# A change to a kernel

A Trainium2 kernel in raw Bass. Each change is traced through the code before it is run; then its result is given, and at the end why.

## The inputs

From the reference program:

~~~python
D_MODEL = 1024
BATCH = 1
SEQ = 512
DEPTH = 1
HEAD_DIM = 64
NSA_HEADS = 8
NSA_KV = 2
SWA_HEADS = 8
SWA_KV = 1
CMP_STRIDE = 16
CMP_LEN = 2 * CMP_STRIDE
CMP_HIDDEN = 256
SEL_LEN = 64
SEL_TOPN = 16
SEL_LOCAL = 2
NSA_WINDOW = 512
SWA_WINDOW = 128
Q_BLOCK = 128
D_FF = 2816
ROPE_THETA = 10000.0
RMS_EPS = 1e-6
FFN_HALF = 0.5
NEG_INF = -1e30
FORCE = 1e9
NSA_Q_W = NSA_HEADS * HEAD_DIM
NSA_KV_W = NSA_KV * HEAD_DIM
NSA_GATE_W = 3 * NSA_HEADS
SWA_Q_W = SWA_HEADS * HEAD_DIM
SWA_KV_W = SWA_KV * HEAD_DIM
IN_WIDTHS = (NSA_Q_W, NSA_KV_W, NSA_KV_W, NSA_KV_W, NSA_KV_W, NSA_KV_W, NSA_KV_W, NSA_GATE_W,
             SWA_Q_W, SWA_KV_W, SWA_KV_W, D_MODEL, D_MODEL)
MIX_WIDTH = D_MODEL
HG_WIDTH = MIX_WIDTH // 2
HG_HEADS = 4
HG_DK = HG_WIDTH // HG_HEADS
HG_CHUNK = 64
S5_WIDTH = MIX_WIDTH - HG_WIDTH
S5_GROUP = 16
S5_GROUPS = S5_WIDTH // S5_GROUP
S5_STATE = 64
IN_WIDTH = 4 * HG_WIDTH + S5_WIDTH
PEER_HEADS = 8
PEER_NKEYS = 128
PEER_TOPK = 16
PEER_QDIM = 256
def setup_inputs(seed=0):
    out = dict(first_inputs(seed))
    for name, value in second_inputs(seed + 1).items():
        if name != "x":
            out[name + "_2"] = value
    return out
def setup_inputs(seed=0):
    import zlib
    import numpy as np
    out = dict(_drawn_inputs(seed))
    spreads = {}
    factors = {'norm_ffn1': 5.092,
     'norm_mix': 8.0,
     'cmp_pe_k': 8.0,
     'cmp_pe_v': 10.223,
     'swa_sinks': 42.266,
     'norm_ffn2': 5.856,
     'ada_b_2': 5.795,
     'norm_mix_w_2': 8.0,
     'norm_ffn_w_2': 49.72,
     'hg_lower_bounds_2': 8.0,
     'hg_gnorm_w_2': 24.949,
     's5_a_re_2': 64.0,
     's5_a_im_2': 26.144,
     's5_log_dt_2': 31.584,
     's5_b_re_2': 35.992,
     's5_b_im_2': 34.72,
     's5_c_re_2': 37.264,
     's5_c_im_2': 32.512,
     's5_glu_w_2': 6.06,
     's5_glu_b_2': 64.0,
     'final_norm_w_2': 8.407}
    for name, (base, spread) in spreads.items():
        noise = np.random.default_rng([zlib.crc32(name.encode()), seed]).standard_normal(out[name].shape)
        drawn = base * np.exp(spread * noise) if base else spread * noise
        out[name] = jnp.asarray(drawn.astype(out[name].dtype))
    for name, factor in factors.items():
        out[name] = (out[name] * factor).astype(out[name].dtype)
    return out
~~~

## The kernel

This version passes the check below. Parts that the changes do not touch are left out, as marked.

~~~python
from contextlib import ExitStack
import numpy as np
import concourse.bass as bass
from concourse import mybir
F32 = mybir.dt.float32
F32R = mybir.dt.float32r
I32 = mybir.dt.int32
BF16 = mybir.dt.bfloat16
U32 = mybir.dt.uint32
ALU = mybir.AluOpType
ACT = mybir.ActivationFunctionType
AX = mybir.AxisListType
P = 128
T = 512
D = 1024
KD = D // P
FF = 2816
KF = FF // P
HD = 64
QT = T // P
CMP = 31
EPS = 1e-6
FAR = 1e30
SLOTS = 4
PARTS = 2
WIDE = 4
# ... lines 27 to 43 left out
    def __init__(self, ctx, nc, name, base=0):
        self.sem = nc.alloc_semaphore(name)
        self.base = base
        ctx.callback(self.retired.append, self.sem)
    @classmethod
    def clear_retired(cls, nc):
        nc.clear_and_free_semaphores(list(cls.retired))
        cls.retired.clear()
    def at(self, n):
        return self.base + n
    def passed(self, n):
        self.base += n
class Steps:
    def __init__(self, ctx, nc, name):
        self.sem = ctx.enter_context(nc.semaphore(name))
        self.n = 0
    def then(self, eng, ins):
        self.n += 1
        ins.then_inc(self.sem, 1)
        eng.wait_ge(self.sem, self.n)
# ... lines 64 to 75 left out
    def __init__(self, k, ctx, part):
        self.k, self.part = k, part
        self.weights = k.sbuf("ada_weights", [P, 2, D], ctx=ctx)
        self.cond = k.sbuf("cond", [P, D], ctx=ctx)
        self.product = k.sbuf("ada_product", [P, 2], ctx=ctx)
        self.terms = k.sbuf("ada_terms", [P, D], ctx=ctx)
# ... lines 82 to 104 left out
        at = bass.ds(i * 2 + (self.part * ADA_FFN + s), 1)
# ... lines 106 to 117 left out
        self.nc, self.ctx, self.dram = nc, ctx, dram
# ... lines 119 to 122 left out
        self.high = self.sbuf("ring_high", [P, PARTS, KD * P], F32R)
        self.low = self.sbuf("ring_low", [P, PARTS, KD * P], F32R)
        self.total = self.sbuf("squares_total", [P, T])
        self.vecs = self.sbuf("vecs", [P, NVEC])
        self.ident = self.sbuf("ident", [P, P])
        self.ones = self.sbuf("ones", [P, P])
        self.rs = self.sbuf("rs", [P, T])
        self.square = self.rs
        self.mod = self.sbuf("mod", [P, 6 * KD])
        self.ps = ctx.enter_context(nc.psum_tensor("ps", [P, BANKS, T], F32))
        self.dve_steps = Steps(ctx, nc, "dve_steps")
# ... lines 134 to 136 left out
        self.high_ready = [self.new_sem(f"high{p}_ready") for p in range(PARTS)]
        self.low_ready = [self.new_sem(f"low{p}_ready", 2) for p in range(PARTS)]
# ... lines 139 to 148 left out
        self.squares_ready = self.new_sem("squares_ready")
# ... lines 150 to 154 left out
        self.folded_ready = self.new_sem("squares_folded")
        self.sumsq_ready = self.new_sem("sumsq_ready")
        self.mean_ready = self.new_sem("mean_ready")
        self.root_ready = self.new_sem("root_ready")
        self.scaled_ready = self.new_sem("scaled_ready")
        self.rounded_ready = self.new_sem("rounded_ready")
    def sbuf(self, name, shape, dtype=F32, ctx=None):
        self.names[name] = self.names.get(name, 0) + 1
        if self.names[name] > 1:
            name = f"{name}_{self.names[name]}"
        return (ctx or self.ctx).enter_context(self.nc.sbuf_tensor(name, shape, dtype))
# ... lines 166 to 176 left out
    def vec(self, name):
        at, n = VEC[name]
        return self.vecs[:, at:at + n]
class Split:
    def __init__(self, k, ctx, name, tiles):
        self.high = k.sbuf(f"{name}_high", [P, tiles, T], F32R, ctx)
        self.low = k.sbuf(f"{name}_low", [P, tiles, T], F32R, ctx)
class Stream:
    def __init__(self, k, iters, chunks, parts=PARTS):
        self.k, self.iters, self.chunks, self.parts = k, iters, chunks, parts
        assert len(chunks) % SLOTS == 0
        self.then = k.heads.pop(0) if k.heads else []
        self.n = len(chunks)
        self.opened = [0] * BANKS
        for _, groups in chunks:
# ... lines 192 to 198 left out
    def load(self, sp, beside=None):
# ... lines 200 to 242 left out
    def low_chunk(self, pool, i, j):
        k = self.k
        s, p = j % SLOTS, j % self.parts
        pool.wait_ge(k.high_ready[p].sem, i * (self.n // self.parts) + k.high_ready[p].at(j // self.parts + 1))
        pool.tensor_tensor(k.lows[p], k.ring[:, s], k.highs[p].bitcast(F32), ALU.subtract)\
            .then_inc(k.low_ready[p].sem, 1)
    def split_low(self, pool, beside=None):
# ... lines 250 to 260 left out
        for j in range(1, self.n):
            self.low_chunk(pool, self.iters - 1, j)
        if self.then:
# ... lines 264 to 273 stand in the diff
            p = j % self.parts
            pe.wait_ge(k.low_ready[p].sem, i * (self.n // self.parts) + k.low_ready[p].at(j // self.parts + 1))
            for bank, out, parts, opens, closes, before in groups:
                if opens:
                    pe.wait_ge(k.emptied[bank].sem, i * self.opened[bank] + k.emptied[bank].at(seen[bank]))
                    seen[bank] += 1
# ... lines 280 to 285 stand in the diff
                    pe.matmul(out, k.highs[p][:, w], low, start=False, stop=False)
                    last = pe.matmul(out, k.lows[p][:, w], high, start=False, stop=final)
            last.then_inc(k.used[p].sem, 1)
    def wait_products(self, eng, i, j):
        p = j % self.parts
        eng.wait_ge(self.k.used[p].sem, i * (self.n // self.parts) + self.k.used[p].at(j // self.parts + 1))
    def finish(self):
        for s in range(SLOTS):
            self.k.loaded[s].passed(16 * self.n // SLOTS * self.iters)
        for p in range(self.parts):
            for sem in (self.k.high_ready, self.k.low_ready, self.k.used):
                sem[p].passed(self.n // self.parts * self.iters)
# ... lines 298 to 310 left out
def split_tiles(k, source, to, at=0):
    tiles = source.shape[1]
# ... lines 313 to 315 left out
        def _(act):
            for t in range(tiles):
                act.activation(to.high[:, at + t], source[:, t], ACT.Copy).then_inc(rounded.sem, 1)
        @block.vector
        def _(dve):
            for t in range(tiles):
                dve.wait_ge(rounded.sem, rounded.at(t + 1))
                dve.tensor_tensor(to.low[:, at + t], source[:, t], to.high[:, at + t].bitcast(F32), ALU.subtract)
# ... lines 324 to 332 left out
    def __init__(self, k):
        self.k = k
    def sum(self, pe):
        k = self.k
        pe.matmul(k.ps[:, self.BANK], k.ones[:], k.total[:], start=True, stop=True).then_inc(k.sumsq_ready.sem, 1)
# ... lines 338 to 349 left out
    def finish(self):
        for s in (self.k.sumsq_ready, self.k.mean_ready, self.k.root_ready):
            s.passed(1)
def setup(k, gain):
# ... lines 354 to 356 left out
    with ExitStack() as tmp:
        sq = k.sbuf("first_squares", [P, KD, T], ctx=tmp)
        arrived = [Signal(tmp, nc, f"first_tiles{n}") for n in range(KD // 2)]
        vecs_in = Signal(tmp, nc, "vecs_loaded")
        with nc.Block() as block:
# ... lines 362 to 381 left out
            def _(pe):
                for p in range(PARTS):
                    pe.sem_inc(k.used[p].sem, 1)
            @block.vector
            def _(dve):
# ... lines 387 to 393 left out
                for t in range(KD):
                    rest_under(k, dve, t, gain)
                    if t >= 1:
                        dve.wait_ge(k.squares_ready.sem, k.squares_ready.at(t + 1))
                        k.dve_steps.then(dve, dve.tensor_tensor(k.total[:], sq[:, 0] if t == 1 else k.total[:], sq[:, t], ALU.add))
            @block.gpsimd
            def _(pool):
# ... lines 401 to 403 left out
                for p in range(PARTS):
                    pool.sem_inc(k.low_ready[p].sem, 2)
                pool.wait_ge(k.high_ready[0].sem, 1)
                pool.tensor_tensor(k.low[:, 0], k.ring[:, 0], k.high[:, 0].bitcast(F32), ALU.subtract)\
# ... lines 408 to 475 stand in the diff
        @block.sync
        def _(sp):
            if early is not None:
                early.load(sp)
            stream.load(sp)
        @block.gpsimd
        def _(pool):
            stream.split_low(pool)
        @block.scalar
        def _(act):
            def square(i, j):
# ... lines 487 to 491 left out
                if j % per == per - 1:
                    t = j // per
                    act.wait_ge(k.emptied[t].sem, i + k.emptied[t].at(1))
# ... lines 495 to 500 stand in the diff
        def _(pe):
            stream.multiply(pe)
        @block.vector
        def _(dve):
            def add_tiles(i):
                for t in range(4):
                    stream.wait_products(dve, i, t * per + per - 1)
                    by = scale if isinstance(scale, float) else scale[:, bass.ds(i * 4 + t, 1)]
# ... lines 509 to 519 stand in the diff
                add_tiles(i)
    stream.finish()
    k.tile_squared.passed(KD)
# ... lines 523 to 534 stand in the diff
    product = k.sbuf(f"{name}_product", [P, 2, T], ctx=ctx)
    gated_ready, product_ready, high_ready, low_ready, scaled = sig
    root = Root(k)
    if True:
        stream = plain_stream(k, k.dram[f"{name}_gu"], 2 * KF, 4, KD, k.u)
        ada = Ada(k, ctx, part)
        with nc.Block() as block:
            @block.sync
            def _(sp):
                ada.start(sp)
                stream.load(sp, lambda i: ada.load(sp, i))
            @block.gpsimd
            def _(pool):
                stream.split_low(pool)
            @block.tensor
            def _(pe):
                root.sum(pe)
                stream.multiply(pe)
            @block.scalar
            def _(act):
                root.root(act)
                def epilogue(i, j):
                    if j % 2 == 0:
                        t = j // 2
                        act.wait_ge(scaled[t].sem, i * 2 + scaled[t].at(1))
                        act.wait_ge(product_ready[t].sem, i + product_ready[t].at(0))
                        act.activation(gated[:, t], k.ps[:, j], ACT.Silu).then_inc(gated_ready[t].sem, 1)
                def after(i, j):
# ... lines 563 to 570 left out
            def _(dve):
# ... lines 572 to 574 left out
                with dve.Fori(0, stream.iters) as i:
                    for t in range(2):
# ... lines 577 to 591 left out
                        dve.tensor_tensor(one(hid.low, i * 2 + t), product[:, t], one(hid.high, i * 2 + t).bitcast(F32),
                                          ALU.subtract).then_inc(low_ready[t].sem, 1)
# ... lines 594 to 602 left out
def reduce_angle(k, dve, angle, turns, sine, cosine):
# ... lines 604 to 608 left out
    step = lambda ins: k.dve_steps.then(dve, ins)
# ... lines 610 to 615 left out
    step(dve.tensor_scalar(cosine, sine, np.pi / 2, None, ALU.add))
    step(dve.tensor_scalar(turns, cosine, edge, None, ALU.is_gt))
# ... lines 618 to 624 stand in the diff
        def _(sp):
            if beside is not None:
                beside.load(sp)
            stream.load(sp)
        @block.gpsimd
        def _(pool):
            stream.split_low(pool)
        @block.tensor
# ... lines 633 to 639 stand in the diff
                def epilogue(i, j):
                    stream.wait_products(act, i, j)
                    act.activation(one(dst, i * 4 + j), k.ps[:, j], beside.FUNCTIONS[i]).then_inc(k.emptied[j].sem, 1)
                stream.scalar(act, epilogue, unrolled=True)
            @block.vector
            def _(dve):
                beside.coefficients(dve)
        else:
            @block.scalar
# ... lines 649 to 660 stand in the diff
                        if root is not None:
                            ins = dve.tensor_tensor(one(dst, i * 4 + t), k.ps[:, t], k.rs[:], ALU.mult)
# ... lines 663 to 671 stand in the diff
    with ExitStack() as tmp:
        scaled = Signal(tmp, k.nc, "gates_scaled")
        with k.nc.Block() as block:
            @block.sync
            def _(sp):
                stream.load(sp)
            @block.gpsimd
            def _(pool):
                stream.split_low(pool)
            @block.tensor
            def _(pe):
                stream.multiply(pe)
            @block.scalar
            def _(act):
                def epilogue(i, j):
                    act.wait_ge(scaled.sem, i * 4 + (j + 1))
                    act.activation(one(dst, i * 4 + j), k.ps[:, j], ACT.Sigmoid).then_inc(k.emptied[j].sem, 1)
                stream.scalar(act, epilogue)
            @block.vector
            def _(dve):
                for i in range(stream.iters):
                    for t in range(4):
                        stream.wait_products(dve, i, t)
                        dve.tensor_tensor(k.ps[:, t], k.ps[:, t], k.rs[:], ALU.mult).then_inc(scaled.sem, 1)
# ... lines 696 to 712 left out
            def _(sp):
                sp.dma_start(raw[:], k.dram["positions"].to_broadcast((P, T))).then_inc(loads.sem, 16)
                sp.dma_start(c.cmp_pe[:], k.dram["cmp_pe"]).then_inc(c.cmp_loaded.sem, 16)
                sp.dma_start(c.cmp_w2[:], k.dram["cmp_w2"]).then_inc(c.cmp_loaded.sem, 16)
                sp.dma_start(c.cmp_w1[:], k.dram["cmp_w1"]).then_inc(c.cmp_loaded.sem, 16)
            @block.vector
            def _(dve):
                dve.wait_ge(loads.sem, 16)
                k.dve_steps.then(dve, dve.tensor_copy(posf[:], raw[:]))
                k.dve_steps.then(dve, dve.tensor_scalar(posf[:], posf[:], k.vec("freq"), None, ALU.mult))
                reduce_angle(k, dve, posf[:], turns[:], c.sin[:], c.cos[:])
                dve.sem_inc(reduced.sem, 1)
            @block.scalar
            def _(act):
                act.wait_ge(reduced.sem, 1)
                act.activation(c.sin[:], c.sin[:], ACT.Sin)
                act.activation(c.cos[:], c.cos[:], ACT.Sin)
# ... lines 730 to 761 left out
        scaled = Signal(tmp, nc, "tables_scaled")
        with nc.Block() as block:
            @block.tensor
            def _(pe):
                for n, t in enumerate(order):
                    if n >= 2:
                        pe.wait_ge(sined.sem, n - 1)
                    pe.matmul(k.ps[:, n % 2], c.rot[:], proj[:, t], start=True, stop=True).then_inc(turned.sem, 1)
            @block.scalar
            def _(act):
                act.wait_ge(cosined.sem, len(keys))
                act.activation(c.cos[:], c.cos[:], ACT.Copy, scale=-SCALE).then_inc(scaled.sem, 1)
                act.wait_ge(sined.sem, len(keys))
                act.activation(c.sin[:], c.sin[:], ACT.Copy, scale=-SCALE).then_inc(scaled.sem, 1)
# ... lines 776 to 804 left out
        hid = k.sbuf("cmp_hid", [P, 2, 2, 2 * CMP], ctx=tmp)
        part = k.sbuf("cmp_part", [P, 2, CMP], ctx=tmp)
# ... lines 807 to 837 left out
            def _(act):
                for t in range(2):
                    act.wait_ge(first.sem, t + 1)
                    for kv in range(2):
                        act.activation(hid[:, kv, t], k.ps[:, 2 * kv + t, 0:2 * CMP], ACT.Gelu_apprx_tanh)\
                           .then_inc(act_done.sem, 1)
# ... lines 844 to 877 left out
        def _(dve):
            for b in range(n_banks):
                dve.wait_ge(turned.sem, turned.at(b + 1))
                for n in range(4 * b, min(4 * b + 4, len(sources))):
                    ins = dve.tensor_copy(dst[n], k.ps[:, b % BANKS, (n % 4) * P:(n % 4 + 1) * P])
                ins.then_inc(copied.sem, 1)
# ... lines 884 to 893 left out
        shifted = Signal(tmp, nc, "cmp_shifted")
# ... lines 895 to 916 left out
            def _(act):
                act.wait_ge(shifted.sem, 1)
                act.activation(probs[:], probs[:], ACT.Exp, scale=-1.0).then_inc(exped.sem, 1)
                for qt in range(QT):
                    act.wait_ge(turned.sem, 2 * qt + 1)
                    act.activation(keyed[:, qt, 0:4], four(2 * qt), ACT.Copy).then_inc(copied_a.sem, 1)
# ... lines 923 to 951 left out
            def _(act):
                act.activation(sigm[:], vtok[:, 2, :, HD:HD + 24], ACT.Sigmoid)
# ... lines 954 to 960 left out
        sem = lambda name: Signal(tmp, nc, name)
# ... lines 962 to 1127 left out
    stream = Stream(k, KD // 4, chunks)
    with ExitStack() as tmp:
        part = k.sbuf("branch_part", [P, 2, T], ctx=tmp)
# ... lines 1131 to 1135 left out
            def _(sp):
                stream.load(sp)
            @block.gpsimd
            def _(pool):
                stream.split_low(pool)
            @block.tensor
            def _(pe):
                stream.multiply(pe)
            @block.scalar
            def _(act):
                stream.scalar(act)
# ... lines 1147 to 1166 left out
def mixer1(k):
    nc = k.nc
    with ExitStack() as ctx:
# ... lines 1170 to 1200 left out
        residual(k, k.dram["w_out"], KD, merged, 1.0, gain=k.vec("norm_ffn2"))
CHUNK = 16
NCH = T // CHUNK
# ... lines 1204 to 1215 stand in the diff
    lanes = lambda ap: ap.rearrange("p h (c j) -> p (h c) j", j=CHUNK)
    heads = lambda ap: ap.rearrange("p h (c j) -> p h c j", j=CHUNK)
    with ExitStack() as outer:
# ... lines 1219 to 1302 left out
        rest = k.sbuf("hg_rest", [P, HEADS2, T], ctx=tmp)
# ... lines 1304 to 1317 left out
            def _(pool):
                k.pool_steps.then(pool, pool.memset(inside[:], 1.0))
                k.pool_steps.then(pool, pool.affine_select(out=inside[:], in_=inside[:], compare_op=ALU.is_ge, fill=0.0,
                                                           base=0, pattern=[[-CHUNK, own]], channel_multiplier=1))
                pool.affine_select(out=inside[:], in_=inside[:], compare_op=ALU.is_ge, fill=0.0, base=CHUNK - 1,
                                   pattern=[[CHUNK, own]], channel_multiplier=-1).then_inc(marked.sem, 1)
# ... lines 1324 to 1406 left out
        sq = k.sbuf("hg_sq", [P, HEADS2, T], ctx=tmp)
        squared = Signal(tmp, nc, "hg_squared")
        summed = Signal(tmp, nc, "hg_squares_summed")
        mean = Signal(tmp, nc, "hg_mean_ready")
        root = Signal(tmp, nc, "hg_root_ready")
        with nc.Block() as block:
            @block.scalar
            def _(act):
                act.activation(sq[:], out, ACT.Square).then_inc(squared.sem, 1)
                act.wait_ge(mean.sem, 1)
                act.activation(sq[:], sq[:], ACT.Sqrt).then_inc(root.sem, 1)
            @block.tensor
            def _(pe):
                pe.wait_ge(squared.sem, 1)
                for h in range(HEADS2):
                    mm = pe.matmul(k.ps[:, h], k.ones[:], sq[:, h], start=True, stop=True)
                mm.then_inc(summed.sem, 1)
# ... lines 1424 to 1433 left out
SPAN = 4
# ... lines 1435 to 1438 left out
class Poles:
    def __init__(self, k, ctx):
# ... lines 1441 to 1458 left out
    def angles(self, dve):
        k, s = self.k, self.small
        step = lambda ins: k.dve_steps.then(dve, ins)
# ... lines 1462 to 1466 left out
        step(dve.tensor_tensor(s[:, 0], self.raw[:, 0], self.raw[:, 2], ALU.mult))
        step(dve.tensor_tensor(s[:, 1], self.raw[:, 1], self.raw[:, 2], ALU.mult))
# ... lines 1469 to 1475 stand in the diff
    def factors(self, dve):
        k, s = self.k, self.small
        step = lambda ins: k.dve_steps.then(dve, ins)
# ... lines 1479 to 1505 left out
class ChunkedS5:
    FUNCTIONS = (ACT.Silu, ACT.Sigmoid, ACT.Copy, ACT.Silu)
    def __init__(self, k, ctx):
# ... lines 1509 to 1527 left out
        step = lambda ins: k.dve_steps.then(dve, ins)
# ... lines 1529 to 1563 left out
    def turns_of_chunks(self, dve):
        k = self.k
        step = lambda ins: k.dve_steps.then(dve, ins)
# ... lines 1567 to 1571 left out
        def twice():
# ... lines 1573 to 1585 left out
        while n < SPANS:
# ... lines 1587 to 1589 left out
            for first in range(0, S5T, fit):
                g = slice(first, first + fit)
                by = lambda m: now[:, m, g].unsqueeze(1).unsqueeze(3).to_broadcast((P, 2, fit, n))
# ... lines 1593 to 1598 left out
            if n < SPANS:
                twice()
# ... lines 1601 to 1607 stand in the diff
        rotated = Signal(tmp, nc, "s5_chunks_rotated")
        scanned = Signal(tmp, nc, "s5_chunks_scanned")
        state = Signal(tmp, nc, "s5_states_ready")
        lagged = Signal(tmp, nc, "s5_lags_multiplied")
        cleared = Signal(tmp, nc, "s5_lags_cleared")
# ... lines 1613 to 1615 left out
        with nc.Block() as block:
            @block.tensor
            def _(pe):
# ... lines 1619 to 1622 left out
                def feed_unit(r):
                    for a in range(4):
                        for at in range(SPAN):
                            for c in range(2):
                                mm = feed(r, a, at, c)
                    mm.then_inc(fed.sem, 1)
                def lags():
                    for a in range(4):
                        for r in range(UNITS):
                            rows = slice(32 * r, 32 * (r + 1))
                            out = k.ps[rows, 7, a * P:(a + 1) * P].rearrange("p (l h) -> p l h", l=SPAN)
                            for c in range(2):
                                mm = pe.matmul(out, s.inputs[:, c, 4 * r + a], s.read[:, 0:SPAN, c, 4 * r + a],
# ... lines 1636 to 1669 left out
            def _(sp):
                sp.wait_ge(fed.sem, UNITS)
                sp.dma_start(s.glu_w, k.dram["glu_w"]).then_inc(s.glu_loaded.sem, 16)
            @block.gpsimd
            def _(pool):
                pool.memset(s.lag[:], 0.0).then_inc(cleared.sem, 1)
# ... lines 1676 to 1715 left out
def s5_glu(k, y, w, loads, out):
    nc = k.nc
    with ExitStack() as tmp:
# ... lines 1719 to 1721 left out
        with nc.Block() as block:
# ... lines 1723 to 1731 left out
            def _(pe):
                pe.wait_ge(loads.sem, 16)
                pe.wait_ge(acted.sem, 4)
                for m in range(4):
                    for x in range(4):
                        mm = pe.matmul(k.ps[:, m], w[:, x, m * P:(m + 1) * P], y[:, x], start=x == 0, stop=x == 3)
                    mm.then_inc(product.sem, 1)
            @block.vector
            def _(dve):
# ... lines 1741 to 1753 stand in the diff
            s5_chunks(k, chunked, state_in)
            state = k.sbuf("s5_mixed", [P, 4, T], ctx=inner)
            s5_glu(k, state_in, chunked.glu_w, chunked.glu_loaded, state)
            split_tiles(k, state, k.u, 4)
        mixed = k.sbuf("hg_mixed", [P, 4, T], ctx=ctx)
        hgrn(k, proj, mixed[:])
        split_tiles(k, mixed, k.u)
    residual(k, k.dram["w_out_2"], KD, k.u, k.mod[:, 2 * KD:3 * KD])
PH = 8
TOPK = 16
LOW = -3.0e38
def top16(k, dve, tables):
    step = lambda ins: k.dve_steps.then(dve, ins)
    for src, work, values, index in tables:
        ins = dve.max(values[:, 0:8], src)
# ... lines 1769 to 1771 left out
        ins = dve.match_replace(work, values[:, 0:8], src, LOW)
    step(ins)
    for src, work, values, index in tables:
        ins = dve.max(values[:, 8:16], work)
    step(ins)
    for src, work, values, index in tables:
        ins = dve.max_index(index[:, 8:16], values[:, 8:16], work)
# ... lines 1779 to 1781 left out
DT = T - GT
WT = 16
HT = 8
NB = DT // WT
# ... lines 1786 to 1790 left out
FETCHED = 6 if GB else 4
# ... lines 1792 to 1796 left out
class Experts:
    def __init__(self, k, ctx):
        sem = lambda name, base=0: Signal(ctx, k.nc, name, base)
# ... lines 1800 to 1813 left out
        self.sum = k.ps[:, 6:8].rearrange("p b n -> p (b n)")
# ... lines 1815 to 1827 left out
    def add_row(self, dve, c):
        rows, by = self.rows[:, c % FETCHED, D:2 * D], self.coef[:, c:c + 1]
        dve.wait_ge(self.gated.sem, c + 1)
        if c == 0:
            dve.tensor_scalar(self.sum, rows, by, None, ALU.mult).then_inc(self.added.sem, 1)
        else:
            dve.wait_ge(self.added.sem, c)
            dve.scalar_tensor_tensor(self.sum, rows, by, self.sum, ALU.mult, ALU.add).then_inc(self.added.sem, 1)
# ... lines 1836 to 1843 left out
class Choices:
    def __init__(self, k, ctx):
        self.names = k.sbuf("choice_names", [P, 2, DT, 2], BF16, ctx)
        self.gates = k.sbuf("choice_gates", [P, PIECES, DT, 2], BF16, ctx)
        self.count = k.sbuf("expert_count", [P, P], BF16, ctx)
def u_chunk(k, iters, per, at, banks, before=None):
# ... lines 1850 to 1854 left out
    return Stream(k, iters, [chunk(e) for e in range(per)], WIDE)
def route(k, x, choices, acts):
    nc = k.nc
# ... lines 1858 to 1864 stand in the diff
        which = k.sbuf("peer_which", [P, PH, 2, TOPK], U32, ctx)
        whichf = k.sbuf("peer_whichf", [P, 2, PH, 2, TOPK], ctx=ctx)
        cand = k.sbuf("peer_cand", [P, PH, TOPK, TOPK], ctx=ctx)
        top = k.sbuf("peer_top", [P, PH, TOPK], ctx=ctx)
        place = k.sbuf("peer_place", [P, PH, TOPK], U32, ctx)
        part = k.sbuf("peer_part", [P, 2, PH, TOPK], U32, ctx)
# ... lines 1871 to 1877 left out
        total = k.sbuf("peer_total", [P, QT, PH], ctx=ctx)
# ... lines 1879 to 1890 left out
        shifted = Signal(ctx, nc, "peer_shifted")
# ... lines 1892 to 1894 left out
        def score(pe, qt):
            for quad in range(4):
                if qt >= 1:
                    pe.wait_ge(ranked.sem, (qt - 1) * 4 + quad + 1)
                for m in range(4):
                    t = 4 * quad + m
                    mm = pe.matmul(k.ps[:, quad, m * P:(m + 1) * P], q[:, t, qt * P:(qt + 1) * P],
# ... lines 1902 to 1906 left out
        stream = u_chunk(k, QT, TURN, 0, (4, 5, 6, 7), lambda e: next_block if e == 12 else None)
        with nc.Block() as block:
            @block.sync
            def _(sp):
                sp.dma_start(keys[:], k.dram["peer_keys"]).then_inc(loads.sem, 16)
                stream.load(sp)
# ... lines 1913 to 2020 left out
def keep_acts(k, x, act, stream, acts, first, banks, after=None):
# ... lines 2022 to 2034 left out
    stream.scalar(act, epilogue, store, unrolled=True)
# ... lines 2036 to 2038 left out
        rest = room[:, 0:3].rearrange("p h a b -> p (h a b)").rearrange("p (s t) -> p s t", t=DT)
# ... lines 2040 to 2060 left out
            def _(act):
                act.wait_ge(turned.sem, 1)
                for b in range(4):
                    act.activation(k.h[:, b], k.ps[:, b], ACT.Copy)
# ... lines 2065 to 2123 left out
        stream = u_chunk(k, U_ITERS, 8, EARLY, (4, 5), weights_of)
        with nc.Block() as block:
            @block.sync
            def _(sp):
                stream.load(sp)
            @block.tensor
            def _(pe):
                stream.multiply(pe)
            @block.gpsimd
            def _(pool):
                for c in range(fetched + FETCHED - 2):
                    x.fetch(k, pool, c)
# ... lines 2136 to 2162 left out
                def low(n):
                    if n <= 8 * U_ITERS:
                        stream.low_chunk(dve, n // 8, n % 8)
# ... lines 2166 to 2195 left out
        weights = k.sbuf("group_weights", [P, 2, NB, 8 * WT], ctx=tmp)
        product = k.sbuf("expert_product", [P, 3, DT], ctx=tmp)
        high = k.sbuf("expert_coef_high", [P, WIDE, DT], F32R, tmp)
        low = k.sbuf("expert_coef_low", [P, WIDE, DT], F32R, tmp)
# ... lines 2200 to 2204 left out
        high_ready = Signal(tmp, nc, "coef_high_ready")
        low_ready = Signal(tmp, nc, "coef_low_ready")
        fetched = PER_U * U_ITERS
        source = lambda j: lambda i: peer_v_rows(k.dram)[bass.ds(i * 8 + j, 1), :, :].rearrange("a p n -> p (a n)")
        stream = Stream(k, V_ITERS, [(source(j), []) for j in range(8)], WIDE)
# ... lines 2210 to 2223 left out
            def _(sp):
                stream.load(sp)
                sp.dma_start(final[:], k.dram["final_rows"]).then_inc(final_loaded.sem, 16)
                sp.wait_ge(final_loaded.sem, 16)
# ... lines 2228 to 2306 left out
def finish_tokens(k, x, final):
    nc = k.nc
    with ExitStack() as tmp:
        gated = k.sbuf("gated_rows", [P, 2, D], ctx=tmp)
        squares = k.sbuf("row_squares", [P, QT], ctx=tmp)
        root = k.sbuf("row_root", [P, QT], ctx=tmp)
        squared = Signal(tmp, nc, "rows_squared")
        rooted = Signal(tmp, nc, "rows_rooted")
        ready = Signal(tmp, nc, "rows_ready")
# ... lines 2316 to 2318 left out
        with nc.Block() as block:
            @block.vector
            def _(dve):
# ... lines 2322 to 2332 left out
                dve.tensor_scalar(root[:], squares[:], 1.0 / D, EPS, ALU.mult, ALU.add).then_inc(squared.sem, 1)
                dve.wait_ge(rooted.sem, 1)
                step(dve.reciprocal(root[:], root[:]))
                for b in range(QT):
                    dve.scalar_tensor_tensor(rows[:, b], rows[:, b], root[:, b:b + 1], final[:], ALU.mult, ALU.mult)\
                       .then_inc(ready.sem, 1)
            @block.scalar
            def _(act):
                act.wait_ge(squared.sem, 1)
                act.activation(root[:], root[:], ACT.Sqrt).then_inc(rooted.sem, 1)
            @block.sync
            def _(sp):
                for b in range(QT):
# ... lines 2346 to 2358 stand in the diff
            weigh(k, x, choices, acts)
        combine(k, x)
def signals_of_loops(k):
    pair = lambda name, base=0: [k.new_sem(f"{name}{b}", base) for b in range(2)]
    k.ffn_signals = (pair("gated_ready"), pair("product_ready", 1), pair("hid_high_ready"), pair("hid_low_ready", 1),
                     pair("unit_scaled"))
    with k.nc.Block() as block:
        @block.vector
        def _(dve):
            for b in range(2):
                dve.sem_inc(k.ffn_signals[1][b].sem, 1)
                dve.sem_inc(k.ffn_signals[3][b].sem, 1)
def build(nc, dram):
    with ExitStack() as ctx:
        acts = nc.dram_tensor("expert_acts", (P, P, DT), F32, kind="Internal").ap()
        weights = nc.dram_tensor("expert_weights", (NB, P, P, WT), F32, kind="Internal").ap()
# ... lines 2375 to 2381 stand in the diff
            signals_of_loops(k)
            ffn(k, "ffn1", 0, k.ffn_signals, then=k.vec("norm_mix"))
            mixer1(k)
# ... lines 2385 to 2395 stand in the diff
def down_chunks(w):
    c = np.zeros((KD, P, 3 * KD, P), w.dtype)
    c[:, :, :KF] = w.reshape(KF, P, KD, P).transpose(2, 1, 0, 3)
# ... lines 2399 to 2401 left out
def projection_columns():
    nq, kc, vc, ksl, vsl, kwn, vwn, ng, sq, sk, sv, ga, gb = np.cumsum(
# ... lines 2404 to 2406 left out
    tiles = [np.r_[head(nq, j), head(nq, 4 + j)] for j in range(4)]
# ... lines 2408 to 2414 left out
def lay_out(a):
# ... lines 2416 to 2424 left out
    tiles = tiles8(w)
# ... lines 2426 to 2438 left out
    tiles = tiles8(first("w_in_2"))
    out["w_in_2"], out["w_in_2_state"] = tiles[:16], tiles[16:]
    out["w_out_2"] = tiles8(first("w_out_2"))
    out["peer_wq"] = tiles8(first("peer_wq_2"))
# ... lines 2443 to 2452 left out
    for n, part in enumerate(("re", "im")):
# ... lines 2454 to 2476 left out
def kernel(**inputs):
# ... lines 2478 to 2481 left out
    dram = {n: nc.dram_tensor(f"in_{n}", a.shape, mybir.dt.from_np(a.dtype), kind="ExternalInput").ap()
            for n, a in arrays.items()}
    dram["y"] = nc.dram_tensor("out_y", (QT, P, D), F32, kind="ExternalOutput").ap()
# ... lines 2485 to 2488 left out
~~~

## The check

Each version is built for the chip and then run in the instruction-level simulator with its race detector on. The run must end, and the outputs must be finite and agree with the reference within bounds. A version can fail by a data race, a semaphore race, a deadlock, NaN or inf, wrong values, a read of memory that it has not written, or a refusal by the build. The simulator fills memory that was never written with NaN and refuses most reads of bytes that still belong to an earlier tile. The race detector takes semaphore waits and drains, with what follows from them, as order. Queue order serves between TensorE's matmuls and transposes, except in the row-tile case below; on another engine it does not order a compute instruction's write after an earlier compute instruction's read, whatever the distance. It also counts as data races, when nothing orders them, two engines on one PSUM bank and 32-partition quadrant, reads included; two matmuls from different row tiles of one tiling mode into one bank and quadrant; and two Pool instructions in which different Q7 cores both read or both write the same 16 partitions, the cores being counted from each operand's start partition. A wait on an engine's compute instruction covers its earlier compute instructions. Most reads of SBUF or PSUM bytes last written under another tensor's name are refused, padding included.

## Change 1, to the kernel above

~~~diff
--- before.py
+++ after.py
@@ -264,10 +264,14 @@
             self.low_chunk(pool, self.iters, 0)
         if beside is not None:
             beside(self.iters - 1)
-    def multiply(self, pe):
-        with pe.Fori(0, self.iters) as i:
+    def multiply(self, pe, ready=None):
+        if ready is not None:
+            self.multiply_once(pe, 0, ready)
+            if self.iters == 1:
+                return
+        with pe.Fori(0 if ready is None else 1, self.iters) as i:
             self.multiply_once(pe, i)
-    def multiply_once(self, pe, i):
+    def multiply_once(self, pe, i, ready=None):
         k = self.k
         seen = [0] * BANKS
         for j, (_, groups) in enumerate(self.chunks):
@@ -280,6 +284,8 @@
                 for m, (tile, high, low) in enumerate(parts):
                     if before is not None:
                         before(pe, i, m)
+                    if ready is not None and j == 0:
+                        ready(pe, m)
                     w = slice(tile * P, (tile + 1) * P)
                     first, final = opens and m == 0, closes and m == len(parts) - 1
                     pe.matmul(out, k.highs[p][:, w], high, start=first, stop=False)
@@ -408,68 +414,72 @@
                     .then_inc(k.low_ready[0].sem, 1)
     k.squares_ready.passed(KD)
     k.tiles_rounded.passed(KD)
-def norm(k, gain, out, shift=None, plain=None, summed=False):
-    nc = k.nc
-    with ExitStack() as tmp:
-        sq = k.sbuf("norm_squares", [P, KD, T], ctx=tmp)
-        total = k.total
-        scaled = sq if plain is None else plain
-        def rest(eng, t):
-            eng.wait_ge(k.rounded_ready.sem, k.rounded_ready.at(t + 1))
-            eng.tensor_tensor(out.low[:, t], sq[:, t], out.high[:, t].bitcast(F32), ALU.subtract)
-        with nc.Block() as block:
-            @block.scalar
-            def _(act):
-                if not summed:
-                    for t in range(KD):
-                        act.activation(sq[:, t], k.h[:, t], ACT.Square).then_inc(k.squares_ready.sem, 1)
-                act.wait_ge(k.mean_ready.sem, k.mean_ready.at(1))
-                act.activation(k.rs[:], k.rs[:], ACT.Sqrt).then_inc(k.root_ready.sem, 1)
-                if plain is None:
-                    for t in range(KD):
-                        act.wait_ge(k.scaled_ready.sem, k.scaled_ready.at(t + 1))
-                        act.activation(out.high[:, t], sq[:, t], ACT.Copy).then_inc(k.rounded_ready.sem, 1)
-            @block.tensor
-            def _(pe):
-                if not summed:
-                    pe.wait_ge(k.folded_ready.sem, k.folded_ready.at(1))
-                pe.matmul(k.ps[:, 0], k.ones[:], total[:], start=True, stop=True).then_inc(k.sumsq_ready.sem, 1)
-            if plain is None:
-                @block.gpsimd
-                def _(pool):
-                    for t in range(1, KD, 2):
-                        rest(pool, t)
-            @block.vector
-            def _(dve):
-                if not summed:
-                    for t in range(1, KD):
-                        dve.wait_ge(k.squares_ready.sem, k.squares_ready.at(t + 1))
-                        ins = dve.tensor_tensor(total[:], sq[:, 0] if t == 1 else total[:], sq[:, t], ALU.add)
-                        if t < KD - 1:
-                            k.dve_steps.then(dve, ins)
-                    ins.then_inc(k.folded_ready.sem, 1)
-                dve.wait_ge(k.sumsq_ready.sem, k.sumsq_ready.at(1))
-                dve.tensor_scalar(k.rs[:], k.ps[:, 0], 1.0 / D, EPS, ALU.mult, ALU.add).then_inc(k.mean_ready.sem, 1)
-                dve.wait_ge(k.root_ready.sem, k.root_ready.at(1))
-                k.dve_steps.then(dve, dve.reciprocal(k.rs[:], k.rs[:]))
-                for t in range(KD):
-                    ins = dve.scalar_tensor_tensor(scaled[:, t], k.h[:, t], gain[:, t:t + 1], k.rs[:],
-                                                   ALU.mult, ALU.mult)
-                    if shift is not None:
-                        k.dve_steps.then(dve, ins)
-                        ins = dve.tensor_scalar(scaled[:, t], scaled[:, t], shift[:, t:t + 1], None, ALU.add)
-                    ins.then_inc(k.scaled_ready.sem, 1)
-                    if plain is None and t % 2 == 1:
-                        rest(dve, t - 1)
-    if not summed:
-        k.squares_ready.passed(KD)
-        k.folded_ready.passed(1)
-    k.scaled_ready.passed(KD)
-    if plain is None:
-        k.rounded_ready.passed(KD)
-    for s in (k.sumsq_ready, k.mean_ready, k.root_ready):
-        s.passed(1)
-def residual(k, weights, kin, moving, scale, early=None, gain=None):
+class ShiftedNorm:
+    def __init__(self, k, ctx, gain, shift, twice=None):
+        self.k, self.gain, self.shift, self.twice = k, gain, shift, twice
+        self.scaled = k.sbuf("norm_scaled", [P, 3, T], ctx=ctx)
+        self.by = k.sbuf("norm_by", [P, T], ctx=ctx) if twice else k.rs
+        sem = lambda name: Signal(ctx, k.nc, f"{name}_{2 if twice else 1}")
+        self.scaled_ready, self.high_ready, self.low_ready = sem("norm_scaled_ready"), sem("norm_high_ready"), sem("norm_low_ready")
+    def sum(self, pe):
+        k = self.k
+        mm = pe.matmul(k.ps[:, 7], k.ones[:], k.total[:], start=True, stop=True)
+        if self.twice:
+            mm = pe.matmul(k.ps[:, 6], k.ones[:], k.total_after, start=True, stop=True)
+        mm.then_inc(k.sumsq_ready.sem, 1)
+    def ready(self, pe, t):
+        pe.wait_ge(self.low_ready.sem, t + 1)
+    def round(self, act):
+        k = self.k
+        act.wait_ge(k.mean_ready.sem, k.mean_ready.at(1))
+        ins = act.activation(self.by[:], self.by[:], ACT.Sqrt)
+        if self.twice:
+            ins.then_inc(k.root_ready.sem, 1)
+            ins = act.activation(k.rs[:], k.rs[:], ACT.Sqrt)
+        ins.then_inc(k.root_ready.sem, 1)
+        for t in range(KD):
+            act.wait_ge(self.scaled_ready.sem, t + 1)
+            act.activation(k.u.high[:, t], self.scaled[:, t % 3], ACT.Identity, bias=self.shift[:, t:t + 1])\
+               .then_inc(self.high_ready.sem, 1)
+    def scale(self, dve):
+        k = self.k
+        step = lambda ins: k.dve_steps.then(dve, ins)
+        dve.wait_ge(k.sumsq_ready.sem, k.sumsq_ready.at(1))
+        ins = dve.tensor_scalar(k.rs[:], k.ps[:, 7], 1.0 / D, EPS, ALU.mult, ALU.add)
+        if self.twice:
+            step(ins)
+            step(dve.tensor_scalar(self.by[:], k.ps[:, 6], 1.0 / D, None, ALU.mult))
+            ins = dve.scalar_tensor_tensor(self.by[:], k.rs[:], EPS, self.by[:], ALU.mult, ALU.add)
+        ins.then_inc(k.mean_ready.sem, 1)
+        dve.wait_ge(k.root_ready.sem, k.root_ready.at(1))
+        step(dve.reciprocal(self.by[:], self.by[:]))
+        def low(t):
+            dve.wait_ge(self.high_ready.sem, t + 1)
+            dve.scalar_tensor_tensor(k.u.low[:, t], self.scaled[:, t % 3], self.shift[:, t:t + 1],
+                                     k.u.high[:, t].bitcast(F32), ALU.add, ALU.subtract).then_inc(self.low_ready.sem, 1)
+        for t in range(KD):
+            if t >= 3:
+                dve.wait_ge(self.low_ready.sem, t - 2)
+            dve.scalar_tensor_tensor(self.scaled[:, t % 3], k.h[:, t], self.gain[:, t:t + 1], self.by[:], ALU.mult, ALU.mult)\
+               .then_inc(self.scaled_ready.sem, 1)
+            if t >= 1:
+                low(t - 1)
+        low(KD - 1)
+    def after(self, dve):
+        if not self.twice:
+            return
+        k = self.k
+        dve.wait_ge(k.root_ready.sem, k.root_ready.at(2))
+        k.dve_steps.then(dve, dve.reciprocal(k.rs[:], k.rs[:]))
+        for t in range(KD):
+            ins = dve.scalar_tensor_tensor(k.h[:, t], k.h[:, t], self.twice[:, t:t + 1], k.rs[:], ALU.mult, ALU.mult)
+        k.dve_steps.then(dve, ins)
+    def finish(self):
+        k = self.k
+        k.sumsq_ready.passed(1)
+        k.mean_ready.passed(1)
+        k.root_ready.passed(2 if self.twice else 1)
+def residual(k, weights, kin, moving, scale, early=None, gain=None, after=None):
     stream = plain_stream(k, weights, KD, 4, kin, moving)
     per = -(-kin // KD)
     with k.nc.Block() as block:
@@ -495,6 +505,9 @@
                     if gain is not None:
                         split_under(k, act, i * 4 + t, gain)
                     act.wait_ge(k.tile_folded.sem, i * 4 + k.tile_folded.at(t))
+                    if after is not None:
+                        n = i * 4 + t
+                        act.activation(k.square_after, k.h[:, n], ACT.Square, scale=after[:, n:n + 1])
                     act.activation(k.square[:], one(k.h, i * 4 + t), ACT.Square).then_inc(k.tile_squared.sem, 1)
             stream.scalar(act, after=square, unrolled=True)
         @block.tensor
@@ -509,11 +522,15 @@
                     dve.scalar_tensor_tensor(one(k.h, i * 4 + t), k.ps[:, t], by, one(k.h, i * 4 + t),
                                              ALU.mult, ALU.add).then_inc(k.emptied[t].sem, 1)
                     dve.wait_ge(k.tile_squared.sem, i * 4 + k.tile_squared.at(t + 1))
+                    if after is not None:
+                        dve.tensor_tensor(k.total_after, k.total_after, k.square_after, ALU.add)
                     dve.tensor_tensor(k.total[:], k.total[:], k.square[:], ALU.add).then_inc(k.tile_folded.sem, 1)
                     if gain is not None:
                         rest_under(k, dve, i * 4 + t, gain)
                     dve.wait_ge(k.tile_folded.sem, i * 4 + k.tile_folded.at(t + 1))
             k.dve_steps.then(dve, dve.memset(k.total[:], 0.0))
+            if after is not None:
+                k.dve_steps.then(dve, dve.memset(k.total_after, 0.0))
             for i in range(stream.iters):
                 if early is not None:
                     early.work(dve, i)
@@ -523,12 +540,12 @@
     k.tile_folded.passed(KD)
     if gain is not None:
         k.tiles_rounded.passed(KD)
-def ffn(k, name, part, sig, early=None, then=None):
+def ffn(k, name, part, sig, early=None, then=None, after=None):
     with ExitStack() as ctx:
         hid = Split(k, ctx, f"{name}_hid", KF)
         with ExitStack() as wide:
             gated_units(k, name, part, sig, hid, wide)
-        residual(k, k.dram[f"{name}_down"], KF, hid, 0.5, early(k, ctx) if early is not None else None, then)
+        residual(k, k.dram[f"{name}_down"], KF, hid, 0.5, early(k, ctx) if early is not None else None, then, after)
 def gated_units(k, name, part, sig, hid, ctx):
     nc = k.nc
     gated = k.sbuf(f"{name}_gated", [P, 2, T], ctx=ctx)
@@ -618,7 +635,7 @@
     step(dve.scalar_tensor_tensor(cosine, turns, -TWO_PI, cosine, ALU.mult, ALU.add))
     step(dve.tensor_scalar(cosine, cosine, edge, -edge, ALU.min, ALU.max))
     step(dve.tensor_scalar(sine, sine, edge, -edge, ALU.min, ALU.max))
-def copy_tiles(k, weights, tiles, dst, moving, beside=None, root=None):
+def copy_tiles(k, weights, tiles, dst, moving, beside=None, root=None, shifted=None):
     stream = plain_stream(k, weights, tiles, 4, KD, moving)
     with k.nc.Block() as block:
         @block.sync
@@ -633,7 +650,9 @@
         def _(pe):
             if root is not None:
                 root.sum(pe)
-            stream.multiply(pe)
+            if shifted is not None:
+                shifted.sum(pe)
+            stream.multiply(pe, shifted.ready if shifted is not None else None)
         if beside is not None:
             @block.scalar
             def _(act):
@@ -649,12 +668,16 @@
             def _(act):
                 if root is not None:
                     root.root(act)
+                if shifted is not None:
+                    shifted.round(act)
                 stream.scalar(act)
             @block.vector
             def _(dve):
                 if root is not None:
                     root.mean(dve)
                     root.inverse(dve)
+                if shifted is not None:
+                    shifted.scale(dve)
                 with dve.Fori(0, stream.iters) as i:
                     for t in range(4):
                         stream.wait_products(dve, i, t)
@@ -663,9 +686,13 @@
                         else:
                             ins = dve.tensor_copy(one(dst, i * 4 + t), k.ps[:, t])
                         ins.then_inc(k.emptied[t].sem, 1)
+                if shifted is not None:
+                    shifted.after(dve)
     stream.finish()
     if root is not None:
         root.finish()
+    if shifted is not None:
+        shifted.finish()
 def gate_tiles(k, weights, tiles, dst, moving, source, split):
     stream = plain_stream(k, weights, tiles, 4, KD, moving)
     rounded = k.tiles_rounded
@@ -1204,12 +1231,6 @@
 HEADS2 = 4
 LANES = HEADS2 * NCH
 S5T = 16
-def modulation(k, gain):
-    with k.nc.Block() as block:
-        @block.vector
-        def _(dve):
-            for n, (name, scale) in enumerate((("norm_mix_w_2", 1), ("norm_ffn_w_2", 4))):
-                dve.scalar_tensor_tensor(gain[:, n], k.mod[:, scale * KD:(scale + 1) * KD], 1.0, k.vec(name), ALU.add, ALU.mult)
 def hgrn(k, proj, out):
     nc = k.nc
     Q, F, V, G = 0, 4, 8, 12
@@ -1469,7 +1490,12 @@
         reduce_angle(k, dve, s[:, 1], s[:, 4], s[:, 3], s[:, 2])
         dve.sem_inc(self.turned.sem, 1)
     def work(self, dve, i):
+        k = self.k
         if i == 0:
+            step = lambda ins: k.dve_steps.then(dve, ins)
+            for n, (name, scale) in enumerate((("norm_mix_w_2", 1), ("norm_ffn_w_2", 4))):
+                step(dve.scalar_tensor_tensor(k.gain[:, n], k.mod[:, scale * KD:(scale + 1) * KD], 1.0, k.vec(name), ALU.add, ALU.mult))
+            step(dve.tensor_tensor(k.gain[:, 2], k.gain[:, 0], k.vec("norm_final"), ALU.mult))
             self.angles(dve)
         else:
             self.factors(dve)
@@ -1601,7 +1627,7 @@
 def s5_chunks(k, s, u):
     nc = k.nc
     with ExitStack() as tmp:
-        part = k.sbuf("s5_part", [P, 2, T], ctx=tmp)
+        part = k.after
         w = (k.total, k.rs)
         x = k.sbuf("s5_x", [P, 2, 2, T], ctx=tmp)
         fed = Signal(tmp, nc, "s5_chunks_fed")
@@ -1741,13 +1767,13 @@
                 for m in range(4):
                     dve.wait_ge(gated.sem, m + 1)
                     dve.tensor_tensor(out[:, m], out[:, m], y[:, m], ALU.mult)
-def mixer2(k, gain):
-    modulation(k, gain)
-    norm(k, gain[:, 0], k.u, k.mod[:, 0:KD])
+def mixer2(k):
     with ExitStack() as ctx:
         state_in = k.sbuf("s5_in", [P, 4, T], ctx=ctx)
         proj = k.sbuf("proj2", [P, 16, T], ctx=ctx)
-        copy_tiles(k, k.dram["w_in_2_state"], 4, state_in, k.u)
+        with ExitStack() as inner:
+            shifted = ShiftedNorm(k, inner, k.gain[:, 2], k.mod[:, 0:KD], k.vec("norm_final"))
+            copy_tiles(k, k.dram["w_in_2_state"], 4, state_in, k.u, shifted=shifted)
         with ExitStack() as inner:
             chunked = ChunkedS5(k, inner)
             copy_tiles(k, k.dram["w_in_2"], 16, proj, k.u, beside=chunked)
@@ -1858,7 +1884,9 @@
     with ExitStack() as ctx:
         q = x.rows[:, 0:4].rearrange("p s (t n) -> p (s t) n", n=T)
         keys = k.sbuf("peer_keys", [P, 2, P], ctx=ctx)
-        copy_tiles(k, k.dram["peer_wq"], 2 * PH, q, k.u)
+        with ExitStack() as inner:
+            shifted = ShiftedNorm(k, inner, k.gain[:, 1], k.mod[:, 3 * KD:4 * KD])
+            copy_tiles(k, k.dram["peer_wq"], 2 * PH, q, k.u, shifted=shifted)
         work = k.sbuf("peer_work", [P, 4, P], ctx=ctx)
         cand_work = k.sbuf("peer_cand_work", [P, PH, TOPK * TOPK], ctx=ctx)
         best = k.sbuf("peer_best", [P, PH, 2, TOPK], ctx=ctx)
@@ -2346,13 +2374,12 @@
                     sp.wait_ge(ready.sem, b + 1)
                     sp.dma_start(k.dram["y"][b], rows[:, b]).then_inc(stored.sem, 16)
                 sp.wait_ge(stored.sem, 16 * QT)
-def peer(k, gain):
+def peer(k):
     with ExitStack() as ctx:
         x = Experts(k, ctx)
         k.widen(ctx)
         with ExitStack() as mid:
             k.u = Split(k, mid, "u", KD)
-            norm(k, gain[:, 1], k.u, k.mod[:, 3 * KD:4 * KD], summed=True)
             choices = Choices(k, mid)
             acts = k.sbuf("kept_acts", [P, ACTS, DT], ctx=mid)
             route(k, x, choices, acts)
@@ -2375,7 +2402,7 @@
         dram = dict(dram, expert_acts=acts, expert_weights=weights)
         Signal.retired.clear()
         k = Kernel(nc, ctx, dram)
-        gain = k.sbuf("gain", [P, 2, KD])
+        k.gain = k.sbuf("gain", [P, 3, KD])
         with ExitStack() as dense:
             k.u = Split(k, dense, "u", KD)
             setup(k, k.vec("norm_ffn1"))
@@ -2385,11 +2412,12 @@
             k.poles = k.sbuf("s5_poles", [P, 4, POLES], ctx=dense)
             k.turns = k.sbuf("s5_unit_turns", [P, 3, S5T], ctx=dense)
             k.bounds = k.sbuf("hg_bounds", [P, 3, HEADS2], ctx=dense)
-            ffn(k, "ffn2", 1, k.ffn_signals, early=Poles)
-            norm(k, k.vec("norm_final"), None, plain=k.h, summed=True)
-            mixer2(k, gain)
+            k.after = k.sbuf("squares_after", [P, 2, T], ctx=dense)
+            k.total_after, k.square_after = k.after[:, 0], k.after[:, 1]
+            ffn(k, "ffn2", 1, k.ffn_signals, early=Poles, after=k.vec("norm_final"))
+            mixer2(k)
         Signal.clear_retired(nc)
-        peer(k, gain)
+        peer(k)
 def tiles8(w):
     kin, n = w.shape
     return w.reshape(kin // P, P, n // P, P).transpose(2, 1, 0, 3).reshape(n // P, P, kin)
~~~

### Trace

1. The hunks in order.
 - `multiply` / `multiply_once`: optional `ready`; trip 0 is peeled and the loop starts at 1.
 - `norm` is removed. `ShiftedNorm` is added: `norm_scaled` [P,3,T], `norm_by`, three Signals, PSUM banks 6 and 7, `sumsq_ready`, `mean_ready`, `root_ready`.
 - `residual`: `after` adds `square_after` (ACT) and `total_after` (DVE add and memset). `ffn` passes it on.
 - `copy_tiles`: `shifted` hooks on PE, ACT and DVE, plus `finish`.
 - `modulation` is removed; `Poles.work` at i == 0 writes `k.gain[:, 0..2]`.
 - `s5_chunks`: `part = k.after`.
 - `mixer2`, `route`, `peer`, `build`: new calls; `k.gain` [P,3,KD]; `k.after` [P,2,T].

2. Peeled loop. For `w_in_2_state`, 4 tiles give one trip: `multiply_once(pe, 0, ready)` and then `return`. For `peer_wq`, 16 tiles give four: trip 0, then `Fori(1, 4)` with i = 1, 2, 3. Waits are `i * (self.n // self.parts) + ...`, so at n = 4 and parts = 2 chunk 0 waits offset 1 at i=0 and 2·1+1 = 3 at i=1, as an unpeeled loop would. `seen` restarts per call, and `i * self.opened[bank]` carries the rest. `finish` still passes all `iters`. Counts hold.

3. Do later chunks need `ready`? Chunk 0 has all KD = 8 parts, so PE waits `low_ready` 1 through 8 there. Chunks 1 to 3 follow on PE, after those waits. `k.u.high` is covered too: ACT increments `high_ready`, DVE waits for it in `low(t)`, and that DVE instruction increments `low_ready`.

4. Could the engines wait in a ring? PE issues `shifted.sum` first and increments `sumsq_ready`, before any `ready` wait. DVE takes it, then `mean_ready`; ACT does its roots; DVE does the reciprocal. `round` and `scale` then exchange `scaled_ready`, `high_ready` and `low_ready` with no wait on PE. ACT reaches `stream.scalar` only after `round`, but `round` never needs the weight stream. DVE reaches `wait_products` after `low(7)`. No cycle.

5. The three-slot ring by hand. t=0 writes slot 0. t=1 writes slot 1, then `low(0)` waits `high_ready` 1. t=2 writes slot 2, then `low(1)`. t=3 waits `low_ready` `t - 2` = 1, so `low(0)`, the DVE reader of slot 0, has completed; ACT's read of slot 0 finished before, through `high_ready` 1. t=7 waits 5, so `low(4)` is done and slot 1 is free. The last, `low(7)`, waits `high_ready` 8. DVE's read of its own scaled tile is ordered through ACT's completion. Every reuse is ordered by a semaphore.

6. Root arithmetic and counts, twice form. rs = mean(h²)+eps, then by = M from bank 6, each under `step`, then by = rs·EPS + by. With r = 1/sqrt(rs), the second norm of h·wf·r is h·wf/sqrt(M + eps/r²), and eps/r² = eps·rs, which matches. ACT roots `by` (root_ready 1), then `rs` (2). `scale` waits `at(1)`, `after` waits `at(2)`, and `finish` passes 2. Both increments are ACT's, in its FIFO, so the first wait cannot be met by the wrong one. In the single form `by` is `k.rs` with EPS in the `tensor_scalar`; one increment, one passed.

7. Does `after` overwrite `k.h` under a pending read? The readers are DVE's scaling instructions. Each increments `scaled_ready`, ACT waits on it before `high_ready`, and DVE waits `high_ready` 8 in `low(7)`, well before `after`. The reciprocal of `rs` is in `step`; the eight tiles are disjoint, and the last is in `step`. The in-place update of `rs` follows ACT's second root. Ordered.

8. PSUM. The Trainium skill's PSUM page makes two engines on one bank and quadrant a collision. PE writes 7 then 6, with the increment on the last; PE completes matmuls in order, so DVE reads both after both writes. The stream meanwhile uses `k.ps[:, t]`, t = 0..3, as the drains show. In `route`, the (4, 5, 6, 7) stream is in a later Block than `copy_tiles`. No conflict.

9. `residual` with `after`. For n = 0: ACT waits `emptied[0]` and `tile_folded.at(0)`, writes `square_after`, then `square` with `tile_squared`. A wait on the second covers the first. DVE adds both; the second add increments `tile_folded`, then DVE waits `at(t + 1)`, so the next `total_after` add sees the previous one. For n = 4 (i=1, t=0) ACT waits 4 folds, so `square_after` was read. Last, n = 7, waits 7, and DVE ends with a wait for 8. `scale=after[:, n:n+1]` gives (h·wf)², with a legal [P,1] pointer scale. ACT is called `unrolled=True`; is i an integer in `n:n+1`? The body of `scalar` is left out, but the word and the DVE's Python `range` agree with an integer.

10. First writers. `total_after` is memset under `step` and `square_after` is written by ACT before DVE reads it. `k.gain[:, 0]` and `[:, 1]` read mod columns 8–15 and 32–39. Part 1's loop has 2·22/4 = 11 trips; with two columns each that is 22, two more after the loop make 24 per part, and `gated_units` closes its Block before `residual`. ADA_FFN is left out; at 24 the two parts cover 0–47, which includes both ranges. `gain[:, 2]` reads `gain[:, 0]` after its `step`. Shift columns 0–7 and 24–31 are also below 48. All other reads of gain are in later Blocks.

11. `part = k.after` has the same shape and dtype as `s5_part`. `total_after`'s last reader is the `sum` matmul in an earlier Block. The bytes keep one tensor name, so no foreign-name read arises.

12. Operands. `ACT.Identity` with a [P,1] bias is in+bias before the rounded write. DVE's low is (scaled + shift) − high, the same fp32 sum. `scalar_tensor_tensor` has two SBUF tensor inputs starting at partition 0; the DVE read of `k.ps` is the only PSUM input. `if twice` tests an access pattern for truth; nothing printed makes that false.

13. Space in ffn2, in bytes. hid 90112, u 32768, h 16384, ring at four 4096-byte slots 16384, high and low 8192 each, total and rs 4096, ident and ones 1024: 177152. `gated` and `product` 8192, Ada 8192+4096+4096 and a few: 24576, giving 201728. `k.after` 4096 gives 205824, against about 208 KiB usable by the SBUF page. The remaining 7,000 or so must hold vecs, mod 192, gain 96, turns 192, bounds 48 and poles; NVEC and POLES are left out, but these are columns of four bytes. It appears to fit. `s5_chunks` peaks unchanged, since `s5_part` leaves. In hgrn the resident 4096 is growth; its total cannot be formed. In `peer` the 6 KiB of `norm_scaled` closes before `work` and `cand_work` open.

14. Removed waits. `scaled_ready`, `rounded_ready` and `folded_ready` belonged to `norm` only and are no longer waited on in the printed lines. `k.total` is still consumed before `s5_chunks` takes it as scratch, and `w_out_2`'s residual memsets it again before the peer's sum.

15. No fault stands. The riskiest new access is `after` rewriting `k.h` in place; `dve.wait_ge(self.high_ready.sem, t + 1)` in `low(KD - 1)` closes it. What remains is space in the hgrn phase and left-out helper lines. The forecast is a pass.

Verdict before the run: it passes the check (chance of passing: 82 in 100).

### Result

The version failed with a semaphore race.

~~~text
SemaphoreRace: DVE (I-9319) increments semaphore 174:norm_scaled_ready_1 from 0 to 1 but is not ordered after Pool (I-8913), which cleared it: on hardware the increment may land before that and be discarded.
~~~

## Trying a fix

Semaphore 174 is `norm_scaled_ready_1`, the untwiced name, so it belongs to `ShiftedNorm` in `route`. `build` calls `Signal.clear_retired(nc)`, likely Pool's clear I-8913, then `peer`; number 174 is likely one freed there. With `norm` gone from `peer`, the `copy_tiles` Block is the first printed after that clear. DVE's I-9319, the t = 0 scaling, waits only on PE and ACT, which wait on nothing from Pool. The private `Signal` in `ShiftedNorm.__init__` set it off; `high_ready` and `low_ready` have the same slip. A repair must use counters never retired, or order the engines after the clear. `k.scaled_ready`, `k.rounded_ready` and `k.folded_ready` stand idle since `norm` went, and `norm` used the first two safely here. They need `at` offsets and `passed(KD)`, as two norms share them.

~~~diff
--- before.py
+++ after.py
@@ -420,6 +420,5 @@
         self.scaled = k.sbuf("norm_scaled", [P, 3, T], ctx=ctx)
         self.by = k.sbuf("norm_by", [P, T], ctx=ctx) if twice else k.rs
-        sem = lambda name: Signal(ctx, k.nc, f"{name}_{2 if twice else 1}")
-        self.scaled_ready, self.high_ready, self.low_ready = sem("norm_scaled_ready"), sem("norm_high_ready"), sem("norm_low_ready")
+        self.scaled_ready, self.high_ready, self.low_ready = k.scaled_ready, k.rounded_ready, k.folded_ready
     def sum(self, pe):
         k = self.k
@@ -429,5 +428,5 @@
         mm.then_inc(k.sumsq_ready.sem, 1)
     def ready(self, pe, t):
-        pe.wait_ge(self.low_ready.sem, t + 1)
+        pe.wait_ge(self.low_ready.sem, self.low_ready.at(t + 1))
     def round(self, act):
         k = self.k
@@ -439,5 +438,5 @@
         ins.then_inc(k.root_ready.sem, 1)
         for t in range(KD):
-            act.wait_ge(self.scaled_ready.sem, t + 1)
+            act.wait_ge(self.scaled_ready.sem, self.scaled_ready.at(t + 1))
             act.activation(k.u.high[:, t], self.scaled[:, t % 3], ACT.Identity, bias=self.shift[:, t:t + 1])\
                .then_inc(self.high_ready.sem, 1)
@@ -455,10 +454,10 @@
         step(dve.reciprocal(self.by[:], self.by[:]))
         def low(t):
-            dve.wait_ge(self.high_ready.sem, t + 1)
+            dve.wait_ge(self.high_ready.sem, self.high_ready.at(t + 1))
             dve.scalar_tensor_tensor(k.u.low[:, t], self.scaled[:, t % 3], self.shift[:, t:t + 1],
                                      k.u.high[:, t].bitcast(F32), ALU.add, ALU.subtract).then_inc(self.low_ready.sem, 1)
         for t in range(KD):
             if t >= 3:
-                dve.wait_ge(self.low_ready.sem, t - 2)
+                dve.wait_ge(self.low_ready.sem, self.low_ready.at(t - 2))
             dve.scalar_tensor_tensor(self.scaled[:, t % 3], k.h[:, t], self.gain[:, t:t + 1], self.by[:], ALU.mult, ALU.mult)\
                .then_inc(self.scaled_ready.sem, 1)
@@ -480,4 +479,6 @@
         k.mean_ready.passed(1)
         k.root_ready.passed(2 if self.twice else 1)
+        for s in (self.scaled_ready, self.high_ready, self.low_ready):
+            s.passed(KD)
 def residual(k, weights, kin, moving, scale, early=None, gain=None, after=None):
     stream = plain_stream(k, weights, KD, 4, kin, moving)
~~~

No new norm increment touches a cleared number. Each norm adds 8 to each of the three counters, and `finish` passes 8, so the second waits for 9 through 16. No buffer is added and six semaphores fewer are allocated. Other increments in that first Block use counters held by `k`, likely permanent; its end should order later Blocks after the clear. A left-out user of `widen`'s semaphores, or a fault later in the peer phase, could still show. Chance of passing: 83 in 100.

The patched version passed the check.

The pass confirms that norm increments on counters outside the cleared set remove the race; it was not run on a chip. The patch cures the fault and gives up no printed overlap or part of the change. That `new_sem` signals are never retired, and that the three stood idle, were guesses at left-out lines. The clear itself still has no printed order before the first Block in `peer`, so a recycled Signal used there would need one. The try asked for counters never retired, which is stricter than the rule: a number that this clear did not touch would also do.

## Why change 1 failed

The rule that decides the case comes from the message: an increment that is to follow the clear of its semaphore must be ordered after it. Freeing a semaphore at build time orders nothing at run time.

Before the change, `norm` used Kernel signals that were still held after the clear, and its Pool ran `rest` behind it. The end of `norm`'s Block, before the `peer_wq` stream, then likely ordered the recycled Signals used later after the clear.

The overview page of the Trainium skill says that engines synchronize only through semaphores. One discarded increment would leave ACT's last wait on `scaled_ready`, for 8, unmet. The failing version was not run on a chip.

The trace in hindsight. No step visited `Signal.clear_retired(nc)`, which stands as context in the diff's last hunk, directly above the changed call `peer(k)`. Step 1 listed "three Signals" and step 6 counted root signals, but neither asked which semaphores the Signals receive. The printed `ctx.callback(self.retired.append, self.sem)` and `clear_and_free_semaphores` point to recycling.

Step 14 treated the removed `norm` signals as harmless because the printed lines no longer wait on them. It missed that they were safe to use right after the clear; the patched version goes back to them. Step 4 noted that the exchange has "no wait on PE", and PE's `sum` begins with no wait. Following that chain back from DVE's first increment would have found no Pool instruction after the clear. That the clear runs on Pool is known only from the message, but the trace ordered no engine's clear.

Step 15's "No fault stands" was therefore false. The space sums of step 13 recount correctly.

To carry over. When a change allocates semaphores, or takes away waits, after a point that clears and frees old ones, trace from the clearing engine to the first increment of each recycled semaphore and name what orders them.
